# A change to a kernel

A Trainium2 kernel in Tile. Each change is traced through the code before it is run; then its result is given, and at the end why.

## The inputs

From the reference program:

~~~python
D_MODEL = 1024
BATCH = 1
SEQ = 128
DEPTH = 2
DEC_BATCH = 1
DEC_SEQ = 1024
PAST_LEN = 128
GRID_W = 64
HEAD_DIM = 64
N_ATT_HEADS = 4
ATT_WIDTH = N_ATT_HEADS * 2 * HEAD_DIM
N_FOURIER_GROUPS = 4
FOURIER_GROUP_DIM = 64
FOURIER_WIDTH = N_FOURIER_GROUPS * FOURIER_GROUP_DIM
N_GMLP_HEADS = 4
GMLP_HEAD_DIM = 64
GMLP_WIDTH = N_GMLP_HEADS * GMLP_HEAD_DIM
CHUNK = 128
MIX_WIDTH = ATT_WIDTH + FOURIER_WIDTH + GMLP_WIDTH
IN_WIDTH = 4 * ATT_WIDTH + 2 * FOURIER_WIDTH + 3 * GMLP_WIDTH
ROPE_THETA = 10000.0
DEEPNORM_ALPHA = (2.0 * DEPTH) ** 0.25
DEEPNORM_BETA = (8.0 * DEPTH) ** -0.25
LN_EPS = 1e-5
RMS_EPS = 1e-5
BLOCK_Q = 128
kernel_name = 'hybrid_diffattn_fnet_gmlp_flow_step'
_drawn_inputs = setup_inputs
def setup_inputs(seed: int = 0) -> dict:
    key = jax.random.key(seed)
    ks = jax.random.split(key, 20)
    f32 = jnp.float32
    def nrm(k, shape, s):
        return jax.random.normal(k, shape, f32) * s
    return {
        'x_prompt': nrm(ks[0], (BATCH, SEQ, D_MODEL), 1.0),
        'x_sample': nrm(ks[1], (DEC_BATCH, DEC_SEQ, D_MODEL), 1.0),
        'c': nrm(ks[2], (DEC_BATCH, D_MODEL), 1.0),
        'cache_k': nrm(ks[3], (DEC_BATCH, DEPTH, N_ATT_HEADS, PAST_LEN, 2 * HEAD_DIM), 1.0),
        'cache_v': nrm(ks[4], (DEC_BATCH, DEPTH, N_ATT_HEADS, PAST_LEN, 2 * HEAD_DIM), 1.0),
        'c_ctx': nrm(ks[5], (D_MODEL,), 1.0),
        'w_ada': nrm(ks[6], (DEPTH, D_MODEL, 3 * D_MODEL), D_MODEL ** -0.5),
        'b_ada': nrm(ks[7], (DEPTH, 3 * D_MODEL), 0.02),
        'w_in': nrm(ks[8], (DEPTH, D_MODEL, IN_WIDTH), D_MODEL ** -0.5),
        'w_out': nrm(ks[9], (DEPTH, MIX_WIDTH, D_MODEL), DEEPNORM_BETA * MIX_WIDTH ** -0.5),
        'lam_q1': nrm(ks[10], (DEPTH, HEAD_DIM), 0.1),
        'lam_k1': nrm(ks[11], (DEPTH, HEAD_DIM), 0.1),
        'lam_q2': nrm(ks[12], (DEPTH, HEAD_DIM), 0.1),
        'lam_k2': nrm(ks[13], (DEPTH, HEAD_DIM), 0.1),
        'subln_w': 1.0 + nrm(ks[14], (DEPTH, 2 * HEAD_DIM), 0.02),
        'fourier_w': nrm(ks[15], (DEPTH, N_FOURIER_GROUPS, FOURIER_GROUP_DIM, FOURIER_GROUP_DIM), FOURIER_GROUP_DIM ** -0.5),
        'gmlp_ws': nrm(ks[16], (DEPTH, N_GMLP_HEADS, CHUNK, CHUNK), CHUNK ** -0.5),
        'gmlp_bs': nrm(ks[17], (DEPTH, N_GMLP_HEADS, CHUNK), 0.02),
        'ln_g': 1.0 + nrm(ks[18], (DEPTH, D_MODEL), 0.02),
        'ln_b': nrm(ks[19], (DEPTH, D_MODEL), 0.02),
    }
def setup_inputs(seed=0):
    import zlib
    import numpy as np
    out = dict(_drawn_inputs(seed))
    spreads = {}
    factors = {'cache_k': 6.319,
     'cache_v': 5.984,
     'lam_q1': 8.0,
     'lam_k1': 8.0,
     'lam_q2': 5.034,
     'lam_k2': 4.164,
     'subln_w': 8.0,
     'gmlp_bs': 8.0}
    for name, (base, spread) in spreads.items():
        noise = np.random.default_rng([zlib.crc32(name.encode()), seed]).standard_normal(out[name].shape)
        drawn = base * np.exp(spread * noise) if base else spread * noise
        out[name] = __import__('jax').numpy.asarray(drawn.astype(out[name].dtype))
    for name, factor in factors.items():
        out[name] = (out[name] * factor).astype(out[name].dtype)
    return out
~~~

## The kernel

This version passes the check below. Parts that the changes do not touch are left out, as marked.

~~~python
import math
from contextlib import ExitStack
import numpy as np
import concourse.bass as bass
import concourse.tile as tile
from concourse import mybir
from concourse._compat import with_exitstack
F32 = mybir.dt.float32
F32R = mybir.dt.float32r
AF = mybir.ActivationFunctionType
ALU = mybir.AluOpType
AX = mybir.AxisListType
D = 1024
L = 2
H = 4
SEQ_S = 1024
SEQ_P = 128
NT = 9
TOK = 1152
CH = 384
KT = 8
ALPHA = (2.0 * L) ** 0.25
LN_EPS = 1e-5
RMS_EPS = 1e-5
LAM_INIT = [0.8 - 0.6 * math.exp(-0.3 * l) for l in range(L)]
SWAP = [k ^ 16 for k in range(32)]
PACE = 2
SHARE = [0.75, 1.25, 1, 1]
EARLY, LATE = 200, 0
MODS_POOL = (1, 4, 7)
MHEAD = 2
MFILL = 450
TAIL = 4
START_X = (1, 2, 0, 1, 1, 1, 1, 2)
START_W = (0, 0, 1, 2, 0, 0, 0, 0)
H_POOL = ()
AFF = 3
NACT = ()
NEARLY = 6
FILL = [1600, 1500, 1500, 2950]
U_Q, U_K, U_V, U_G, U_F, U_GF, U_U, U_VM, U_GM = 0, 4, 8, 12, 16, 18, 20, 22, 24
X_TAGS = {"wr": ("wraw", "woraw", "wada", "tabr", "mr", "ba"), "z": ("zz", "sh", "gt", "vT", "gmt", "gmg", "fot", "vs", "bd", "pqp", "ws", "kc", "vc", "Pp", "modacc"), "Q": ("Q", "bdr", "wsr", "h32"),
          "sq": ("sq", "wft", "dftp", "msq", "bds", "cb")}
X_BUFS = {"wr": 2, "z": 3, "Q": 2, "sq": 3, "X": 2}
X_TAGS = {n: t for t, names in X_TAGS.items() for n in names}
def f(ap):
    return ap.bitcast(F32)
@with_exitstack
def backbone_step(ctx, tc, xs, xp, cT, w_ada, b_ada, w_in, w_out, ckT, cv, lamv, wf, wsT, bsT,
                  ln_g, ln_b, cst, rope, dft, y_s, y_p, new_k, new_v):
    nc = tc.nc
    pe, dve, act, pool, sp = nc.tensor, nc.vector, nc.scalar, nc.gpsimd, nc.sync
    cp = ctx.enter_context(tc.tile_pool(name="cp", bufs=1))
    hp = ctx.enter_context(tc.tile_pool(name="hp", bufs=1))
    wp = ctx.enter_context(tc.tile_pool(name="wp", bufs=3))
    bp = ctx.enter_context(tc.tile_pool(name="bp", bufs=1))
    st = ctx.enter_context(tc.tile_pool(name="st", bufs=4))
    ps = ctx.enter_context(tc.tile_pool(name="ps", bufs=1, space=bass.MemoryType.PSUM))
    dr = ctx.enter_context(tc.tile_pool(name="dr", bufs=1, space=bass.MemoryType.DRAM))
    def psS(shape=(128, 3, 512), name="S"):
        return ps.tile(list(shape), F32, name=name, tag="S", bufs=2)
    def psM(shape=(128, 512), name="mm"):
        return ps.tile(list(shape), F32, name=name, tag="mm", bufs=2)
    def tW(shape, name="w", dt=F32R):
        return wp.tile(list(shape), dt, name=name, tag="W", bufs=3)
    def tX(shape, name="x", dt=F32):
        tag = X_TAGS.get(name, "X")
        return wp.tile(list(shape), dt, name=name, tag=tag, bufs=X_BUFS[tag])
    def tB(tag, shape, name, dt=F32R):
        return bp.tile(list(shape), dt, name=name, tag=tag, bufs=2)
    def tR(shape=(128, TOK), name="r", dt=F32):
        return bp.tile(list(shape), dt, name=name, tag="R", bufs=3)
    def tP(shape=(128, TOK), name="p", dt=F32):
        return bp.tile(list(shape), dt, name=name, tag="P", bufs=3)
    def tA(shape=(128, 2, NT, 256), name="a", dt=F32R):
        return bp.tile(list(shape), dt, name=name, tag="A", bufs=1)
    def small(shape, name, bufs=3, dt=F32):
        return st.tile(list(shape), dt, name=name, tag=name, bufs=bufs)
    cs = cp.tile([128, 256], F32, name="cs")
    sp.dma_start(cs, cst[:, 0:256])
    ident, onesm = cs[:, 0:128], cs[:, 128:256]
    rp = cp.tile([128, 2, SEQ_S], F32, name="rp")
    epsr = cp.tile([128, 1], F32, name="epsr")
    halfn = cp.tile([128, 1], F32, name="halfn")
    dve.memset(epsr, RMS_EPS)
    dve.memset(halfn, -0.5)
    sel2 = cp.tile([128, 2, 2], F32, name="sel2")
    dve.memset(sel2, 0.0)
    for c in range(2):
        dve.memset(sel2[:, c, c:c + 1], 1.0)
    csil = cp.tile([128, KT, 2], F32, name="csil")
    cb = tX([128, 34], "cb")
    modT = [cp.tile([128, 2, KT, 2], F32, name=f"modT{l}") for l in range(L)]
    gate_d = dr.tile([L, 2, D], F32, name="gate_d")
    x1_d = [dr.tile([128, D], F32, name=f"x1_{t}") for t in range(NT)]
    mix_d = [dr.tile([128, NT, 6, 128], F32, name=f"mix_{l}") for l in range(L)]
    neglam = cp.tile([128, L], F32, name="neglam")
    subs = cp.tile([128, L], F32, name="subs")
    qlo = [cp.tile([128, 2, 128], F32R, name=f"qlo{i}") for i in range(2)]
    qps = [cp.tile([128, 2, 128], F32, name=f"qp{i}") for i in range(2)]
    for t in qlo + qps:
        pool.memset(t if t.dtype == F32 else f(t), 0.0)
    def silu_c():
        sp.dma_start(cb, cT)
        c_in = cb[:, 0:16]
        e = tX([128, KT * 2], "gt")
        t = act.activation(e, c_in, AF.Tanh, scale=0.5)
        with tc.issue_after(t.ins):
            act.preload_act_table_set("natural_log_exp_and_others")
        dve.tensor_scalar(e, e, 0.5, 0.5, op0=ALU.mult, op1=ALU.add)
        c2 = csil.rearrange("p k c -> p (k c)")
        dve.tensor_tensor(c2, c_in, e, op=ALU.mult)
    def small_consts():
        lt = tB("K", [128, 512], "lamt", F32)
        sp.dma_start(lt, lamv.partition_broadcast(128))
        pr = tB("V", [128, 256], "lamp", F32)
        dve.tensor_tensor(pr, lt[:, 0:256], lt[:, 256:512], op=ALU.mult)
        s = tX([128, 4], "gt")
        dve.tensor_reduce(s, pr.rearrange("p (a d) -> p a d", a=4), axis=AX.X, op=ALU.add)
        act.activation(s, s, AF.Exp)
        for l in range(L):
            dve.scalar_tensor_tensor(neglam[:, l:l + 1], s[:, L + l:L + l + 1], -LAM_INIT[l], s[:, l:l + 1],
                                     op0=ALU.add, op1=ALU.subtract)
            dve.tensor_scalar(subs[:, l:l + 1], cb[:, 32 + l:33 + l], -0.5 * (1.0 - LAM_INIT[l]), None, op0=ALU.mult)
    def mods_bias(l, part):
        ba = tX([2, D], "ba")
        sp.dma_start(ba, b_ada[l, part * D:(part + 1) * D].partition_broadcast(2))
        return ba
    def mods_finish(l, part, acc, ba):
        for n in range(2):
            dve.tensor_tensor(ba[:, n * 512:(n + 1) * 512], acc[n], ba[:, n * 512:(n + 1) * 512], op=ALU.add)
        if part == 2:
            sp.dma_start(gate_d[l], ba)
            return
        pt = psM((128, KT, 2), "modt")
        for kt in range(KT):
            pe.transpose(pt[:, kt, :], ba[:, kt * 128:(kt + 1) * 128], ident[0:2, 0:2])
        if part == 1:
            dve.tensor_scalar(modT[l][:, 1], pt, 1.0, None, op0=ALU.add)
        else:
            dve.tensor_copy(modT[l][:, 0], pt)
    def mods(l, part):
        acc = [tX([128, D], "macc") for _ in range(2)]
        for kt in range(KT):
            w = tX([128, D], "wada")
            sp.dma_start(w, w_ada[l, kt * 128:(kt + 1) * 128, part * D:(part + 1) * D])
            for c in range(2):
                k = csil[:, kt, c:c + 1]
                if kt == 0:
                    dve.tensor_scalar(acc[c], w, k, None, op0=ALU.mult)
                elif c == 1 and kt in MODS_POOL:
                    act.activation(w, w, AF.Copy, scale=k)
                    pool.tensor_tensor(acc[c], acc[c], w, op=ALU.add)
                else:
                    dve.scalar_tensor_tensor(acc[c], w, k, acc[c], op0=ALU.mult, op1=ALU.add)
            yield 1000
        ba = mods_bias(l, part)
        mres = psS((2, 2, 512), "mres")
        for n in range(2):
            for c in range(2):
                pe.matmul(mres[:, n], lhsT=sel2[:, c], rhs=acc[c][:, n * 512:(n + 1) * 512], start=c == 0, stop=c == 1)
        mods_finish(l, part, [mres[:, n] for n in range(2)], ba)
        yield 1000
    def norm_stats(src, parts=2):
        bs = small([128, 4, 6], "bns", 2)[:, :parts]
        for i in range(parts):
            dve.bn_stats(bs[:, i], src[:, i * D // parts:(i + 1) * D // parts])
        mv = small([128, 2], "mv")
        dve.bn_aggr(mv, bs)
        rs = small([128, 2], "rs")
        dve.tensor_scalar(rs[:, 0:1], mv[:, 1:2], LN_EPS, None, op0=ALU.add)
        pool.tensor_tensor(rs[:, 1:2], rs[:, 0:1], halfn, op=ALU.pow)
        return mv[:, 0:1], rs[:, 1:2]
    def normalize(dst, src, on_act=False):
        mu, rstd = norm_stats(src)
        if on_act:
            nb = small([128, 1], "nb")
            dve.scalar_tensor_tensor(nb, mu, -1.0, rstd, op0=ALU.mult, op1=ALU.mult)
            act.activation(dst, src, AF.Identity, bias=nb, scale=rstd)
        else:
            dve.tensor_scalar(dst, src, mu, rstd, op0=ALU.subtract, op1=ALU.mult)
    x68 = []
    def load_x0(t):
        if t in (5, 6, 8):
            if t == 6:
                x68.append(tB("K", (128, 2, D), "x0", F32))
            xn = tX((128, D), "x0") if t == 5 else x68[0][:, t // 8]
        else:
            xn = (tR if t % 2 else tP)((128, D), "x0")
        sp.dma_start(xn, xp if t == 8 else xs[t * 128:(t + 1) * 128])
        return xn
    Hc = {}
    def new_h(c):
        Hc[c] = hp.tile([128, 2, KT, CH], F32R, name=f"H{c}", tag=f"H{c}", bufs=1)
    def make_h(l, t, xn):
        cnd = 1 if t == 8 else 0
        c, o = t // 3, (t % 3) * 128
        for half in range(2):
# ... lines 199 to 213 left out
            pool.tensor_tensor(lo, h32, f(hi), op=ALU.subtract)
    def make_h_pair(l, c, kp, xs3, h32):
        if c == 1 and kp % 2 == 0:
            pts = [psM((128, CH), "xt") for _ in range(2)]
# ... lines 218 to 236 left out
    def start(proj):
        raw = [hp.tile([128, 3, KT, 256], F32, name="wa", tag=f"H{c}", bufs=1) for c in (1, 2)]
# ... lines 239 to 244 left out
        def project(q):
            for kt in (2 * q, 2 * q + 1):
                for i in range(3):
                    for n, (a, b) in enumerate(((0, 0), (0, 1), (1, 0))):
                        pe.matmul(z[:, i, :CH], lhsT=proj.w[i][:, a, kt, :], rhs=Hc[0][:, b, kt, :],
                                  start=kt == 0 and n == 0, stop=kt == KT - 1 and n == 2)
# ... lines 251 to 297 left out
        for kp in range(4):
            make_h_pair(0, 2, kp, xn[6:9], h2[:, kp % 2])
    def load_unit(l, u, hi, lo, eng=pool, name="wraw"):
        raw = tX([128, KT, 128], name)
        sp.dma_start(raw, w_in[l, u].rearrange("p (k m) -> p k m", k=KT))
        act.activation(hi, raw, AF.Copy)
        eng.tensor_tensor(lo, raw, f(hi), op=ALU.subtract)
    def load_w128(l, u, name="wraw"):
        w = tW([128, 2, KT, 128], "w128")
        load_unit(l, u, w[:, 0], w[:, 1], name=name)
        return w
    def load_w256(l, u):
        whi, wlo = tW([128, KT, 256], "whi"), tW([128, KT, 256], "wlo")
        for j in range(2):
            load_unit(l, u + j, whi[:, :, j * 128:(j + 1) * 128], wlo[:, :, j * 128:(j + 1) * 128], dve if j else pool)
        return whi, wlo
    def mm_dims(w, c, late=None):
        z = psM((128, CH), "z")
        n = 0
        for kt in range(KT):
            for a, b in ((0, 0), (0, 1), (1, 0)):
                pe.matmul(z, lhsT=w[:, a, kt, :], rhs=Hc[c][:, b, kt, :], start=n == 0, stop=n == 23)
                n += 1
            if kt == 3 and late:
                late()
            yield 486
        return z
    def mm_tok(w, ts):
        z = psM((128, len(ts), 256), "zt")
        for i, t in enumerate(ts):
            c, o = t // 3, (t % 3) * 128
            n = 0
            for kt in range(KT):
                for a in range(2):
                    pe.matmul(z[:, i, :], lhsT=Hc[c][:, a, kt, o:o + 128],
                              rhs=w[0][:, kt, :], start=n == 0, stop=False)
                    n += 1
                yield 218
            for kt in range(KT):
                pe.matmul(z[:, i, :], lhsT=Hc[c][:, 0, kt, o:o + 128],
                          rhs=w[1][:, kt, :], start=False, stop=kt == KT - 1)
                if kt % 2:
                    yield 218
        return z
    def silu_to(dst, z, tmp):
        act.activation(tmp, z, AF.Exp, scale=-1.0)
        act.activation(tmp, tmp, AF.Ln, bias=1.0)
        act.activation(tmp, tmp, AF.Exp, scale=-1.0)
        dve.tensor_tensor(dst, z, tmp, op=ALU.mult)
    def rotate(z, c, scale, dst, prompt):
        n = CH if c < 2 else 256
        zz = tX([128, CH], "zz")
        sh = tX([128, CH], "sh")
        act.activation(zz, z, AF.Copy, scale=scale)
# ... lines 352 to 361 left out
    def split_k(K, sl, src):
        for m, a, b in ((0, 0, 64), (1, 64, 0)):
            act.activation(K[a:a + 64, m, sl], src[a:a + 64], AF.Copy)
            pool.tensor_tensor(K[b:b + 64, m, sl], src[a:a + 64], f(K[a:a + 64, m, sl]), op=ALU.subtract)
    res = {}
    class KUnit:
        def __init__(self, l, h):
            self.u = (l, U_K + h)
            self.l, self.h = l, h
        def begin(self):
            K = self.K = tB("K", [128, 2, TOK], "K")
            kp = self.kp = small([128, 128], "kp", 2)
            kc = tX([128, 128], "kc")
            sp.dma_start(kc, ckT[self.l, self.h])
            split_k(K, slice(SEQ_S, TOK), kc)
            res["k", self.l, self.h] = K, kp
        def chunk(self, c, z):
            r = rotate(z, c, 1.0, None, [(self.kp, slice(0, 128))])
            split_k(self.K, slice(c * CH, c * CH + r.shape[1]), r)
            if c == 2:
                sp.dma_start(new_k[self.l, self.h], self.kp)
    class QUnit:
        def __init__(self, l, h):
            self.u = (l, U_Q + h)
            self.key = ("q", l, h)
        def begin(self):
            self.r, self.p = tR(name="qr"), qps[self.key[2] % 2]
            res[self.key] = self.r, self.p
        def chunk(self, c, z):
            halves = [slice(64 * m, 64 * m + 64) for m in range(2)]
            rotate(z, c, 0.125, self.r, [(self.p[r, m], r) for m, r in enumerate(halves)])
    class VUnit:
        def __init__(self, l, h):
            self.u = (l, U_V + h)
            self.l, self.h = l, h
        def begin(self):
            V = self.V = tB("V", [128, 2, NT, 128], "V")
            self.vp = small([128, 128], "vp", 2)
            vc = tX([128, 128], "vc")
            sp.dma_start(vc, cv[self.l, self.h])
            act.activation(V[:, 0, 8], vc, AF.Copy)
            pool.tensor_tensor(V[:, 1, 8], vc, f(V[:, 0, 8]), op=ALU.subtract)
            res["v", self.l, self.h] = V, self.vp
        def chunk(self, c, z):
            vT = tX([128, CH], "vT")
            act.activation(vT, z, AF.Copy)
            return lambda: self.turn(c, vT)
        def turn(self, c, vT):
            V = self.V
            pt = psM((128, 3, 128), "vt")
            for j in range(3):
                pe.transpose(pt[:, j], vT[:, j * 128:(j + 1) * 128], ident)
            n = 3 if c < 2 else 2
            sl = slice(3 * c, 3 * c + n)
            act.activation(V[:, 0, sl], pt[:, :n], AF.Copy)
            if c == 2:
                act.activation(self.vp, pt[:, 2], AF.Copy)
                sp.dma_start(new_v[self.l, self.h], self.vp)
            dve.tensor_tensor(V[:, 1, sl], pt[:, :n], f(V[:, 0, sl]), op=ALU.subtract)
    class GUnit:
        def __init__(self, l, u, key):
            self.u = (l, u)
            self.key = key
        def begin(self):
            self.gs = res[self.key] = tR(name="gs")
        def chunk(self, c, z):
            silu_to(self.gs[:, c * CH:(c + 1) * CH], z, tX([128, CH], "gt"))
    finished = set()
    class Units:
        def __init__(self, units):
            self.units, self.w, self.loaded = units, {}, 0
        def load_to(self, i, name="wraw"):
            while self.loaded <= min(i, len(self.units) - 1):
                self.w[self.loaded] = load_w128(*self.units[self.loaded].u, name)
                self.loaded += 1
        def gen(self, which, together=False, chunks=(0, 1, 2)):
            late = None
            for g in ([which] if together else [[i] for i in which]):
                self.load_to(g[-1])
                if chunks[0] == 0:
                    for i in g:
                        self.units[i].begin()
                for c in chunks:
                    for i in g:
                        z = yield from mm_dims(self.w[i], c, late)
                        with tc.high_priority(offset=LATE):
                            late = self.units[i].chunk(c, z)
                        if c == chunks[0] and i == g[0]:
                            self.load_to(g[-1] + 1)
                        yield 0
                for i in g if chunks[-1] == 2 else ():
                    del self.w[i]
                    finished.add(self.units[i].u)
            if late:
                late()
    class Stream:
        def __init__(self, *gens):
            self.gens, self.debt = list(gens), 0.0
        def fill(self, ns):
            self.debt += ns
            while self.gens and self.debt > 0:
                try:
                    self.debt -= next(self.gens[0])
                except StopIteration:
                    self.gens.pop(0)
            if not self.gens:
                self.debt = 0.0
        def until(self, *units):
            while self.gens and not finished.issuperset(units):
                self.debt = 0.0
                self.fill(1)
        def drain(self):
            self.fill(float("inf"))
            self.debt = 0.0
    def softmax_diff(l, p1, p2, zz, name):
        rz = small([128, 2], "rz")
        dve.reciprocal(rz, zz)
        pool.tensor_scalar(p2, p2, rz[:, 1:2], neglam[:, l:l + 1], op0=ALU.mult, op1=ALU.mult)
        return dve.scalar_tensor_tensor(p1, p1, rz[:, 0:1], p2, op0=ALU.mult, op1=ALU.add)
    def square_o(o, n):
        sq = tX([128, 256], "sq")
        act.activation(sq[:, :n], o, AF.Square)
        return sq
    def finish_o(l, o, ms, sq, n, gs, sl):
        pe.matmul(ms, lhsT=onesm, rhs=sq[:, :n], start=True, stop=True)
        dve.scalar_tensor_tensor(gs[:, sl], o, subs[:, l:l + 1], gs[:, sl], op0=ALU.mult, op1=ALU.mult)
        m = tX([128, 256], "msq")[:, :n]
        act.activation(m, ms, AF.Identity, bias=epsr)
        act.activation(sq[:, :n], m, AF.Ln)
        act.activation(sq[:, :n], sq[:, :n], AF.Exp, scale=-0.5)
        pool.tensor_tensor(m, m, sq[:, :n], op=ALU.mult)
        pool.tensor_tensor(m, m, sq[:, :n], op=ALU.mult)
        pool.tensor_tensor(gs[:, sl], gs[:, sl], sq[:, :n], op=ALU.mult)
        dve.scalar_tensor_tensor(gs[:, sl], m, 3.0, gs[:, sl], op0=ALU.subtract, op1=ALU.mult)
    class Head:
        def __init__(self, l, h):
            self.l, self.h = l, h
            (self.K, self.kp), (self.qr, self.qp) = (res.pop((n, l, h)) for n in "kq")
        def begin_values(self):
            (self.V, self.vp), self.gs = (res.pop((n, self.l, self.h)) for n in "vg")
        def pack(self, p):
            qr, qs = self.qr, slice(p * 256, p * 256 + 256)
            Q = self.Q = tX([128, 2, 256], "Q", F32R)
            act.activation(Q[0:64, 0], qr[0:64, qs], AF.Copy)
            act.activation(Q[64:128, 0], qr[0:64, qs], AF.Copy)
            act.activation(Q[64:128, 1], qr[64:128, qs], AF.Copy)
            act.activation(Q[0:64, 1], qr[64:128, qs], AF.Copy)
            return Q
        def low(self, i, Q):
            ql = slice((i % 2) * 128, (i % 2) * 128 + 128)
            for m in range(2):
                r = slice(64 * m, 64 * m + 64)
                pool.tensor_tensor(qlo[i % 2][r, m], self.qr[r, i * 128:(i + 1) * 128], f(Q[r, m, ql]), op=ALU.subtract)
        def score(self, Q, i, m, zz):
            S, K = psS(), self.K
            ql = slice((i % 2) * 128, (i % 2) * 128 + 128)
            for e, q in enumerate((Q[:, m, ql], qlo[i % 2][:, m])):
                for n in range(3):
                    pe.matmul(S[:, n, :CH], lhsT=q, rhs=K[:, m, n * CH:(n + 1) * CH], start=e == 0, stop=e == 1)
            nm = small([128, 1], "nm", 4)
            dve.tensor_reduce(nm, S[:, :, :CH], axis=AX.XY, op=ALU.max, negate=True)
            P = tP(name="P")
            act.activation(P.rearrange("p (c k) -> p c k", c=3), S[:, :, :CH], AF.Exp, bias=nm,
                           accum_out=zz[:, m:m + 1])
            return P
        def transpose(self, i, a):
            if i % 2 == 0:
                self.A = tA()
            T = psS((128, 3, 4, 128), "T")
            ql = slice((i % 2) * 128, (i % 2) * 128 + 128)
            for kt in range(NT):
                pe.transpose(T[:, kt // 3, kt % 3, :], a[:, kt * 128:(kt + 1) * 128], ident)
            hi = self.A[:, 0, :, ql].rearrange("p (c k) q -> p c k q", c=3)
            lo = self.A[:, 1, :, ql].rearrange("p (c k) q -> p c k q", c=3)
            act.activation(hi, T[:, :, 0:3], AF.Copy)
            dve.tensor_tensor(lo, T[:, :, 0:3], f(hi), op=ALU.subtract)
        def values(self, p):
            pv = psS((128, 2, 256), "pv")
            for kt in range(NT):
                for e, (a, b) in enumerate(((0, 0), (0, 1), (1, 0))):
                    pe.matmul(pv[:, 0, :], lhsT=self.V[:, a, kt, :], rhs=self.A[:, b, kt, :],
                              start=kt == 0 and e == 0, stop=kt == 8 and e == 2)
            sq = square_o(pv[:, 0], 256)
            return lambda: finish_o(self.l, pv[:, 0], pv[:, 1], sq, 256, self.gs, slice(p * 256, (p + 1) * 256))
        def store(self):
            sp.dma_start(mix_d[self.l][:, :, self.h, :], self.gs.rearrange("p (t k) -> p t k", t=NT))
        def prompt(self):
            l = self.l
            nm = small([128, 2], "nmp", 2)
            zz = small([128, 2], "zzp", 2)
            P = tX([128, 2, 128], "Pp")
            for m in range(2):
                S = psM((128, 128), "sp")
                pe.matmul(S, lhsT=self.qp[:, m], rhs=self.kp, start=True, stop=True)
                dve.tensor_reduce(nm[:, m:m + 1], S, axis=AX.X, op=ALU.max, negate=True)
                act.activation(P[:, m], S, AF.Exp, bias=nm[:, m:m + 1], accum_out=zz[:, m:m + 1])
                yield 0.5 * PACE
            softmax_diff(l, P[:, 0], P[:, 1], zz, "p")
            yield 0.5 * PACE
            pt = psM((128, 128), "atp")
            pe.transpose(pt, P[:, 0], ident)
            aT = P[:, 1]
            act.activation(aT, pt, AF.Copy)
            yield 0.5 * PACE
            pv = psM((128, 2, 128), "pvp")
            pe.matmul(pv[:, 0], lhsT=self.vp, rhs=aT, start=True, stop=True)
            sq = square_o(pv[:, 0], 128)
            yield 0.5 * PACE
            finish_o(l, pv[:, 0], pv[:, 1], sq, 128, self.gs, slice(SEQ_S, TOK))
    def attention(l, fill):
        hd = Qn = None
        turn = None
        done = None
        side = Stream()
        for n in range(8 * H + 2):
            h, i = min(n // 8, H - 1), n % 8
            if n < 8 * H:
                if i == 0:
                    fill.until((l, U_K + h), (l, U_Q + h), (l, U_V + h))
                    hd = Head(l, h)
                    Qn = hd.pack(0)
                    hd.low(0, Qn)
                if i % 2 == 0:
                    Q = Qn
                zz = small([128, 2], "zz2", 4)
                with tc.high_priority(offset=EARLY):
                    p1 = hd.score(Q, i, 0, zz)
                if i < 7:
                    hd.low(i + 1, Qn)
                with tc.high_priority(offset=EARLY):
                    side.fill(1)
                yield h, 0
                with tc.high_priority(offset=EARLY):
                    p2 = hd.score(Q, i, 1, zz)
                if i % 2 == 0 and i < 6:
                    Qn = hd.pack(i // 2 + 1)
                with tc.high_priority(offset=EARLY):
                    side.fill(1)
                yield h, 1
            if done:
                if done[1] == 0:
                    fill.until((l, U_G + done[0].h))
                    done[0].begin_values()
                with tc.high_priority(offset=EARLY):
                    finish = done[0].values(done[1])
                with tc.high_priority(offset=EARLY):
                    side.fill(1)
                yield h, 2
                with tc.high_priority(offset=EARLY):
                    finish()
                if done[1] == 0:
                    side.gens.append(done[0].prompt())
                if done[1] == 3:
                    with tc.high_priority(offset=EARLY):
                        side.drain()
                    done[0].store()
                done = None
            if turn:
# ... lines 620 to 623 left out
                    done = th, ti // 2
                turn = None
                with tc.high_priority(offset=EARLY):
                    side.fill(1)
                yield h, 3
            if n < 8 * H:
                with tc.high_priority(offset=EARLY):
                    softmax_diff(l, p1, p2, zz, "s")
                turn = hd, i, p1
    TG = [[0, 1], [2, 3], [4, 5], [6, 7], [8]]
    def local_u(l):
        ug = res["u", l] = tB("V", [128, NT, 256], "ug", F32)
        w = load_w256(l, U_U)
        for ts in TG:
            z = yield from mm_tok(w, ts)
            act.activation(ug[:, ts[0]:ts[-1] + 1], z, AF.Copy)
        w = load_w256(l, U_GM)
        for ts in TG:
            z = yield from mm_tok(w, ts)
            t = tX([128, 2, 256], "gmt")[:, :len(ts)]
            g = tX([128, 2, 256], "gmg")[:, :len(ts)]
            silu_to(g, z, t)
            sl = ug[:, ts[0]:ts[-1] + 1]
            pool.tensor_tensor(sl, sl, g, op=ALU.mult)
    def local_vm(l):
        vm = res["vm", l] = tB("K", [128, NT, 256], "vm", F32)
        w = load_w256(l, U_VM)
        for ts in TG:
            z = yield from mm_tok(w, ts)
            n = len(ts) * H
            v = vm[:, ts[0]:ts[-1] + 1]
            act.activation(v, z, AF.Copy)
            mv = small([128, 2 * H, 2], "mvv", 2)
            rs = small([128, 2 * H], "rsv", 2)
            for i in range(n):
                b6 = small([128, 6], "b6", 4)
                dve.bn_stats(b6, v[:, i // H, (i % H) * 64:(i % H) * 64 + 64])
                dve.bn_aggr(mv[:, i], b6)
            dve.tensor_scalar(rs[:, :n], mv[:, :n, 1], LN_EPS, None, op0=ALU.add)
            pool.tensor_tensor(rs[:, :n], rs[:, :n], halfn.to_broadcast([128, n]), op=ALU.pow)
            yield 0
            for i in range(n):
                sl = v[:, i // H, (i % H) * 64:(i % H) * 64 + 64]
                dve.tensor_scalar(sl, sl, mv[:, i, 0:1], rs[:, i:i + 1], op0=ALU.subtract, op1=ALU.mult)
    def local_f(l):
        ff = [tX((128, 4, 256), "ff") for _ in range(2)]
        fp = [small([128, 128], n, 2) for n in ("vp", "kp")]
        res["f", l] = ff, fp
        w = load_w256(l, U_F)
        for ts in TG:
            z = yield from mm_tok(w, ts)
            t = ts[0] % 4
            if ts[0] == 8:
                for j in range(2):
                    act.activation(fp[j], z[:, 0, j * 128:(j + 1) * 128], AF.Copy)
            else:
                act.activation(ff[ts[0] // 4][:, t:t + 2], z, AF.Copy)
    def local_gmlp(l):
        ug, vm = (res.pop((n, l)) for n in ("u", "vm"))
        bs = small([128, H], "bs", 1)
        sp.dma_start(bs, bsT[l])
        vr = tA((128, 2, NT, 256), "vr")
        for j in range(2):
            cj = slice(j * 128, (j + 1) * 128)
            ws = tX([128, 2, 128], "ws")
            sp.dma_start(ws, wsT[l, :, 2 * j:2 * j + 2])
            wsr = tX([128, 2, 2, 128], "wsr", F32R)
            split(wsr[:, 0], wsr[:, 1], ws)
            split(vr[:, 0, :, cj], vr[:, 1, :, cj], vm[:, :, cj], dve if j else pool)
            mg = tP((128, NT, 128), "mg")
            for hh in range(2):
                h = 2 * j + hh
                ch = slice(h * 64, (h + 1) * 64)
                for t0, t1 in ((0, 5), (5, 9)):
                    s = psS((128, t1 - t0, 64), "sg")
                    for n, (a, b) in enumerate(((0, 0), (0, 1), (1, 0))):
                        pe.matmul(s, lhsT=wsr[:, a, hh, :], rhs=vr[:, b, t0:t1, ch], start=n == 0, stop=n == 2)
                    dve.scalar_tensor_tensor(mg[:, t0:t1, hh * 64:(hh + 1) * 64], s, bs[:, h:h + 1],
                                             ug[:, t0:t1, ch], op0=ALU.add, op1=ALU.mult)
                    yield 400
            mt = tP((128, NT, 128), "mt")
            pt = psS((128, 3, 4, 128), "mtt")
            for t in range(NT):
                pe.transpose(pt[:, t // 3, t % 3], mg[:, t], ident)
            act.activation(mt.rearrange("p (a t) k -> p a t k", a=3), pt[:, :, 0:3], AF.Copy)
            sp.dma_start(mix_d[l][:, :, 4 + j, :], mt)
            yield 1000
    def split(hi, lo, src, eng=None):
        act.activation(hi, src, AF.Copy)
        (eng or pool).tensor_tensor(lo, src, f(hi), op=ALU.subtract)
    def fourier_weights(l, j):
        wt = tX([128, 64], "wft")
        sp.dma_start(wt, wf[l, j])
        bd = tX([128, 2, 128], "bd")
        pool.memset(bd, 0.0)
        pw = psS((128, 2, 64), "pw")
        bds = tX([128, 2, 128], "bds")
        sp.dma_start(bds, cst[:, 256:512].rearrange("p (q k) -> p q k", q=2))
        for q in range(2):
            pe.matmul(pw[:, q], lhsT=bds[:, q], rhs=wt, start=True, stop=True)
        for g in range(2):
            r = slice(64 * g, 64 * g + 64)
            dve.tensor_copy(bd[r, :, 64 * g:64 * g + 64], pw[r])
        bdr = tX([128, 2, 2, 128], "bdr", F32R)
        split(bdr[:, 0], bdr[:, 1], bd)
        return bdr
    def fourier_tables(l, eo, tab):
        for hf in range(2):
            raw = tX((128, 2, 512), "tabr")
            sp.dma_start(raw, dft[eo, hf].rearrange("p (a n) -> p a n", a=2))
            sl = slice(2 * hf, 2 * hf + 2)
            split(tab[0][:, sl], tab[1][:, sl], raw, dve if hf else pool)
    PASSES = ((0, 0), (0, 1), (1, 0))
    def fourier_prepare(l):
        ff, fp = res.pop(("f", l))
        tab = {1: (tB("K", [128, 4, 512], "tabk"), tB("V", [128, 4, 512], "tabv"))}
        fourier_tables(l, 1, tab[1])
        yield 0
        fo, bdr = [], []
        for j in range(2):
            cj = slice(j * 128, (j + 1) * 128)
            w = tW((128, 4, 4, 128), "fo")
            fo.append(w)
            for eo, op in ((1, ALU.subtract), (0, ALU.add)):
                t = tX((128, 4, 128), "fot")
                dve.tensor_tensor(t, ff[0][:, :, cj], ff[1][:, :, cj], op=op)
                split(w[:, 2 * eo], w[:, 2 * eo + 1], t, pool if eo else dve)
            yield 0
        for j in range(2):
            bdr.append(fourier_weights(l, j))
            yield 0
        ta = tA((128, 2, 4, 512), "taba")
        tab[0] = ta[:, 0], ta[:, 1]
        fourier_tables(l, 0, tab[0])
        res["four", l] = fo, bdr, tab, fp
        yield 0
    def local_fourier(l):
        gsf = [res.pop(("gf", l, j)) for j in range(2)]
        fo, bdr, tab, fp = res.pop(("four", l))
        dftp = tX((128, 256), "dftp")
        sp.dma_start(dftp, cst[:, 512:768])
        for j in range(2):
            cj = slice(j * 128, (j + 1) * 128)
            w, bd = fo[j], bdr[j]
            PQ = tW((128, 2, 2, 2, 256), "PQ")
            F = res["F", l, j] = tR(name="F")
# ... lines 770 to 803 left out
            U = uv[:, 0].rearrange("p (e k) -> p e k", e=2)
# ... lines 805 to 812 left out
    def load_w_out(l):
        wo = {}
        def load(kt, hi, lo):
            raw = tX((128, D), "woraw")
            sp.dma_start(raw, w_out[l, kt * 128:(kt + 1) * 128, :])
            split(hi, lo, raw, dve if kt in (1, 2, 3) else pool)
            wo[kt] = hi, lo
# ... lines 820 to 822 left out
        h2 = hp.tile([128, 6, D], F32R, name="wo2", tag="H2", bufs=1)
# ... lines 824 to 829 left out
    MIX = (0, 1, 2, 3, 6, 7, 4, 5)
    def load_mix(l, t, first=False):
        mr = tX((128, 6, 128), "mr0" if first else "mr")
        sp.dma_start(mr, mix_d[l][:, t])
        mx = hp.tile([128, 2, KT, 128], F32R, name="mx0", tag="H1", bufs=1) if first else tW((128, 2, KT, 128), "mx")
        split(mx[:, 0, 0:6], mx[:, 1, 0:6], mr, dve if t == 8 else pool)
        return mx
    def out_proj(l, wo, mx):
        gate = tR((128, D), "gate")
        ln = tB("K", [128, 2, D], "ln", F32)
        lng, lnb = ln[:, 0], ln[:, 1]
        sp.dma_start(gate, gate_d[l, 0:1, :].partition_broadcast(128))
        sp.dma_start(lng, ln_g[l:l + 1].partition_broadcast(128))
        sp.dma_start(lnb, ln_b[l:l + 1].partition_broadcast(128))
        F = [res.pop(("F", l, j)) for j in range(2)]
        for t in (0, 1, 2, 3, 4, 5, 8, 6, 7):
# ... lines 846 to 855 left out
            for n in range(nc_):
                z = psM((128, w), "y")
                ns = slice(n * w, (n + 1) * w)
                i = 0
                for k, kt in enumerate(MIX):
                    for a, b in PASSES:
                        pe.matmul(z, lhsT=mx[:, a, k, :], rhs=wo[kt][b][:, ns], start=i == 0, stop=i == 23)
                        i += 1
                dve.tensor_tensor(r[:, ns], z, gate[:, ns], op=ALU.mult)
# ... lines 865 to 868 left out
            if last:
                mu, rstd = norm_stats(r, nc_)
                for ns in (slice(0, 512), slice(512, D)):
                    dve.scalar_tensor_tensor(r[:, ns], r[:, ns], mu, lng[:, ns], op0=ALU.subtract, op1=ALU.mult)
                for ns in (slice(0, 512), slice(512, D)):
                    dve.scalar_tensor_tensor(r[:, ns], r[:, ns], rstd, lnb[:, ns], op0=ALU.mult, op1=ALU.add)
                    sp.dma_start(y_s[t * 128:(t + 1) * 128, ns], r[:, ns])
                continue
            normalize(r, r, on_act=True)
            pool.tensor_tensor(r, r, lng, op=ALU.mult)
            dve.tensor_tensor(r, r, lnb, op=ALU.add)
            if l + 1 < L:
                sp.dma_start(x1_d[t], r)
                normalize(x, r, on_act=True)
                if t // 3 not in Hc:
                    new_h(t // 3)
                make_h(l + 1, t, x)
            else:
                sp.dma_start(y_p if t == 8 else y_s[t * 128:(t + 1) * 128], r)
    def projection(l):
        units = []
        for h in range(H):
            units += [KUnit(l, h), VUnit(l, h), QUnit(l, h), GUnit(l, U_G + h, ("g", l, h))]
        return Units(units)
    silu_c()
    proj = projection(0)
    start(proj)
    for l in range(L):
        if l:
            proj = projection(l)
        fill = Stream(proj.gen(range(0, 3), together=True, chunks=(0, 1, 2) if l else (2,)), proj.gen(range(3, 4 * H)),
                      local_vm(l), local_u(l), local_f(l))
        extra = [mods(l, 2)] + ([mods(l + 1, 0), mods(l + 1, 1)] if l + 1 < L else [])
        extra = Stream(*extra)
        with tc.manual_schedule(engines={mybir.EngineType.PE}):
            for n, (h, step) in enumerate(attention(l, fill)):
                fill.fill(FILL[h] * SHARE[step])
                if h >= MHEAD:
                    extra.fill(MFILL)
        extra.drain()
        fill.drain()
        post = Stream(local_gmlp(l), fourier_prepare(l))
        fill.gens.append(Units([GUnit(l, U_GF + j, ("gf", l, j)) for j in range(2)]).gen(range(2)))
        fill.fill(1000)
        while fill.gens:
            post.fill(700)
            fill.fill(1500)
        post.drain()
        Hc.clear()
        Stream(local_fourier(l)).drain()
        out_proj(l, load_w_out(l), load_mix(l, 0, first=True))
def _constants():
    g = np.arange
    cst = np.zeros((128, 768), np.float32)
    cst[:, 0:128] = np.eye(128)
    cst[:, 128:256] = 1.0 / 128
    a = 2 * np.pi * (np.outer(g(64), g(64)) % 64) / 64
    for i in range(2):
        s = slice(64 * i, 64 * i + 64)
        cst[s, 256 + 64 * i:320 + 64 * i] = np.cos(a)
        cst[s, 384 + 64 * i:448 + 64 * i] = -np.sin(a)
    a = 2 * np.pi * (np.outer(g(128), g(128)) % 128) / 128
    cst[:, 512:640] = np.cos(a) / math.sqrt(128 * 64)
    cst[:, 640:768] = np.sin(a) / math.sqrt(128 * 64)
    inv = (np.float32(10000.0) ** (-g(16, dtype=np.float32) / np.float32(16))).astype(np.float32)
    tok = g(SEQ_S)
    rope = np.zeros((128, 2, SEQ_S), np.float32)
    for p in range(128):
        ax, half, fr = (p % 64) // 32, (p % 32) // 16, p % 16
# ... lines 938 to 952 left out
def kernel(**inputs):
# ... lines 954 to 977 left out
    }
    outs = {"y_s": (SEQ_S, D), "y_p": (SEQ_P, D), "new_k": (L, H, 128, SEQ_P), "new_v": (L, H, SEQ_P, 128)}
    arrays = {f"in_{k}_dram": np.ascontiguousarray(v) for k, v in arrays.items()}
    nc = bacc.Bacc("TRN2", target_bir_lowering=False, num_devices=1, dynamic_dma_scratch_size=1024)
    args = [nc.dram_tensor(k, v.shape, mybir.dt.from_np(v.dtype), kind="ExternalInput").ap()
            for k, v in arrays.items()]
    args += [nc.dram_tensor(f"out_{k}_dram", s, F32, kind="ExternalOutput").ap() for k, s in outs.items()]
# ... lines 985 to 990 left out
~~~

## The check

Each version is built for the chip and then run in the instruction-level simulator with its race detector on. The run must end, and the outputs must be finite and agree with the reference within bounds. A version can fail by a data race, a semaphore race, a deadlock, NaN or inf, wrong values, a read of memory that it has not written, or a refusal by the build. The simulator fills memory that was never written with NaN and refuses most reads of bytes that still belong to an earlier tile. Tile gives a tile its slot at its first write; tiles of one tag take their slots in the order in which the code first writes them, while other ready work may be reordered; a deadlock over slots is found when the kernel is built. The race detector takes semaphore waits and drains, with what follows from them, as order. Queue order serves between TensorE's matmuls and transposes, except in the row-tile case below; on another engine it does not order a compute instruction's write after an earlier compute instruction's read, whatever the distance. It also counts as data races, when nothing orders them, two engines on one PSUM bank and 32-partition quadrant, reads included; two matmuls from different row tiles of one tiling mode into one bank and quadrant; and two Pool instructions in which different Q7 cores both read or both write the same 16 partitions, the cores being counted from each operand's start partition. A wait on an engine's compute instruction covers its earlier compute instructions. Most reads of SBUF or PSUM bytes last written under another tensor's name are refused, padding included.

## Change 1, to the kernel above

~~~diff
--- before.py
+++ after.py
@@ -28,8 +28,8 @@
 SHARE = [0.75, 1.25, 1, 1]
 EARLY, LATE = 200, 0
 MODS_POOL = (1, 4, 7)
-MHEAD = 2
-MFILL = 450
+MHEADS = (0, 1)
+MFILL = 480
 TAIL = 4
 START_X = (1, 2, 0, 1, 1, 1, 1, 2)
 START_W = (0, 0, 1, 2, 0, 0, 0, 0)
@@ -37,9 +37,9 @@
 AFF = 3
 NACT = ()
 NEARLY = 6
-FILL = [1600, 1500, 1500, 2950]
+FILL = [2450, 2450, 1600, 1700]
 U_Q, U_K, U_V, U_G, U_F, U_GF, U_U, U_VM, U_GM = 0, 4, 8, 12, 16, 18, 20, 22, 24
-X_TAGS = {"wr": ("wraw", "woraw", "wada", "tabr", "mr", "ba"), "z": ("zz", "sh", "gt", "vT", "gmt", "gmg", "fot", "vs", "bd", "pqp", "ws", "kc", "vc", "Pp", "modacc"), "Q": ("Q", "bdr", "wsr", "h32"),
+X_TAGS = {"wr": ("wraw", "woraw", "wada", "tabr", "mr", "ba"), "z": ("zz", "sh", "gt", "vT", "gmt", "gmg", "fot", "vs", "bd", "pqp", "ws", "kc", "vc", "Pp", "modacc", "vg", "fg"), "Q": ("Q", "bdr", "wsr", "h32"),
           "sq": ("sq", "wft", "dftp", "msq", "bds", "cb")}
 X_BUFS = {"wr": 2, "z": 3, "Q": 2, "sq": 3, "X": 2}
 X_TAGS = {n: t for t, names in X_TAGS.items() for n in names}
@@ -93,6 +93,8 @@
     modT = [cp.tile([128, 2, KT, 2], F32, name=f"modT{l}") for l in range(L)]
     gate_d = dr.tile([L, 2, D], F32, name="gate_d")
     x1_d = [dr.tile([128, D], F32, name=f"x1_{t}") for t in range(NT)]
+    f_d = [dr.tile([128, NT, 256], F32, name=f"f_{l}") for l in range(L)]
+    vm_d = [dr.tile([128, NT, 256], F32, name=f"vm_{l}") for l in range(L)]
     mix_d = [dr.tile([128, NT, 6, 128], F32, name=f"mix_{l}") for l in range(L)]
     neglam = cp.tile([128, L], F32, name="neglam")
     subs = cp.tile([128, L], F32, name="subs")
@@ -646,12 +648,11 @@
             sl = ug[:, ts[0]:ts[-1] + 1]
             pool.tensor_tensor(sl, sl, g, op=ALU.mult)
     def local_vm(l):
-        vm = res["vm", l] = tB("K", [128, NT, 256], "vm", F32)
         w = load_w256(l, U_VM)
         for ts in TG:
             z = yield from mm_tok(w, ts)
             n = len(ts) * H
-            v = vm[:, ts[0]:ts[-1] + 1]
+            v = tX([128, 2, 256], "vg")[:, :len(ts)]
             act.activation(v, z, AF.Copy)
             mv = small([128, 2 * H, 2], "mvv", 2)
             rs = small([128, 2 * H], "rsv", 2)
@@ -665,19 +666,26 @@
             for i in range(n):
                 sl = v[:, i // H, (i % H) * 64:(i % H) * 64 + 64]
                 dve.tensor_scalar(sl, sl, mv[:, i, 0:1], rs[:, i:i + 1], op0=ALU.subtract, op1=ALU.mult)
-    def local_f(l):
+            sp.dma_start(vm_d[l][:, ts[0]:ts[-1] + 1], v)
+    def load_vm(l):
+        vm = res["vm", l] = tB("K", [128, NT, 256], "vm", F32)
+        sp.dma_start(vm, vm_d[l])
+        yield 0
+    def load_f(l):
         ff = [tX((128, 4, 256), "ff") for _ in range(2)]
         fp = [small([128, 128], n, 2) for n in ("vp", "kp")]
+        for i in range(2):
+            sp.dma_start(ff[i], f_d[l][:, 4 * i:4 * i + 4])
+            sp.dma_start(fp[i], f_d[l][:, 8, i * 128:(i + 1) * 128])
         res["f", l] = ff, fp
+        yield 0
+    def local_f(l):
         w = load_w256(l, U_F)
         for ts in TG:
             z = yield from mm_tok(w, ts)
-            t = ts[0] % 4
-            if ts[0] == 8:
-                for j in range(2):
-                    act.activation(fp[j], z[:, 0, j * 128:(j + 1) * 128], AF.Copy)
-            else:
-                act.activation(ff[ts[0] // 4][:, t:t + 2], z, AF.Copy)
+            fg = tX([128, 2, 256], "fg")[:, :len(ts)]
+            act.activation(fg, z, AF.Copy)
+            sp.dma_start(f_d[l][:, ts[0]:ts[-1] + 1], fg)
     def local_gmlp(l):
         ug, vm = (res.pop((n, l)) for n in ("u", "vm"))
         bs = small([128, H], "bs", 1)
@@ -896,14 +904,15 @@
     for l in range(L):
         if l:
             proj = projection(l)
-        fill = Stream(proj.gen(range(0, 3), together=True, chunks=(0, 1, 2) if l else (2,)), proj.gen(range(3, 4 * H)),
-                      local_vm(l), local_u(l), local_f(l))
+        fill = Stream(proj.gen(range(0, 3), together=True, chunks=(0, 1, 2) if l else (2,)),
+                      proj.gen(range(3, 7)), local_f(l), proj.gen(range(7, 11)), local_vm(l),
+                      proj.gen(range(11, 4 * H)), load_vm(l), load_f(l), local_u(l))
         extra = [mods(l, 2)] + ([mods(l + 1, 0), mods(l + 1, 1)] if l + 1 < L else [])
         extra = Stream(*extra)
         with tc.manual_schedule(engines={mybir.EngineType.PE}):
             for n, (h, step) in enumerate(attention(l, fill)):
                 fill.fill(FILL[h] * SHARE[step])
-                if h >= MHEAD:
+                if h in MHEADS:
                     extra.fill(MFILL)
         extra.drain()
         fill.drain()
~~~

### Trace

1. The diff, in order.
 - `MHEAD = 2` becomes `MHEADS = (0, 1)` and `MFILL` 450 becomes 480: this moves when `extra` (`mods`) is emitted (tags wr, X, S, mm).
 - `FILL` becomes `[2450, 2450, 1600, 1700]`: the emission pace of the projection work beside attention.
 - `X_TAGS` puts `vg` and `fg` in tag z (3 buffers).
 - New DRAM tiles `f_d` and `vm_d`.
 - `local_vm` works in a `vg` tile and stores it. `load_vm` reads it back into a K tile.
 - `local_f` stores `fg`. `load_f` reads it into two `ff` tiles (tag X) and two small tiles.
 - The `fill` stream is split: units 3..6, `local_f`, units 7..10, `local_vm`, units 11..15, `load_vm`, `load_f`, `local_u`.
 - `extra.fill` runs only in heads 0 and 1.

2. New DRAM tiles: who writes before the read? `TG` covers tiles 0..8, so the five `dma_start(vm_d[l][:, ts[0]:ts[-1] + 1], v)` cover all nine, as do those to `f_d`. `load_f` reads 0..3, 4..7 and 8. Every read follows in code under the same tile name, so Tile tracks the dependence. Shapes agree: `[128, len(ts), 256]`, and `[128, 128]` for `fp`. DMAs touch only SBUF and DRAM, which is legal.

3. In-place use of `vg`: the Copy writes `v`, `bn_stats` reads it, and `tensor_scalar` rewrites it after a `yield 0`. One tile of 2 KiB lives through this. z has three slots, and nothing in that chain needs a later PE instruction. This closes.

4. W slots (3) at the splits. While unit 6 runs its first chunk, `self.load_to(g[-1] + 1)` loads unit 7. `load_w256` in `local_f` then takes two more. Live are unit 7, `whi` and `wlo`: three. The slots of units 5 and 6 are freed by matmuls already emitted. The split before `local_vm` has the same form with units 9, 10 and 11. No cycle.

5. X slots (2): can `ff` block `macc`? Head 0 has 26 yields (n=0 gives 2, n=1 gives 3, then 3 and 4 alternately) and head 1 has 28, 54 in all, so `extra` gets 54*480 = 25920. In layer 0 the last call of the third `mods` comes at 26000, so it falls to `extra.drain()`. Its `macc` tiles therefore hold X while `load_f` is emitted. Their release needs only the later `mres` matmuls, and no PE instruction before those reads `ff`. The `ff` DMAs wait and nothing cycles.

6. mm slots: `psM` has `bufs=2`. `mm_dims` keeps one `z` open through all its yields. `prompt` opens `pvp` and yields before `finish_o`, whose `pe.matmul(ms, ...)` writes and whose later ops read that same tile. `VUnit.turn` opens `vt` inside the next `mm_dims` at `if kt == 3 and late`, with `z` open. Can all three be live at once?

7. When is `pvp` open? For head h, the turn of i=1 sets `done` at n=8h+2. At n=8h+3 the prompt is appended after `finish()`. Each `side.fill(1)` runs one step, since each yield costs 0.5*PACE = 1.
 - n=8h+3, after the turn: step 1.
 - n=8h+4: steps 2 and 3 after the scores, step 4 (`atp`) after the turn.
 - n=8h+5, after the first score: step 5 opens `pvp`, then `yield h, 0`.
 - The fill after the second score is step 6, which finishes it.

 So the open window is one yield, n=8h+5 step 0, with `fill.fill(FILL[h] * 0.75)`. (The turn's lines 620 to 623 are left out; `done = th, ti // 2` is printed, and completion on odd `ti` follows from `transpose` filling `A` by pairs.)

8. Position of the fill stream, layer 0. The `until` at n=0 finishes K0, V0 and Q0 and runs one step of G0, leaving debt at -485. Counting P from the start of unit 3, calls run while P < B, with B = 1 plus the fills. One chunk is 8*486 = 3888 and one unit 11664. `local_f` is 9*(8+4)*218 = 23544. Starts: G0 0, K1 11664, V1 23328, Q1 34992, `local_f` 46656, G1 70200, K2 81864, V2 93528, Q2 105192.

9. Head 0. Before n=5 the shares sum to 2+3+3+4+3 = 15, so B = 36751, and the window ends at 38588.5. The last `vt` of V1 is emitted in Q1 chunk 0, kt 3, in the call at P = 34992 + 3*486 = 36450. That is below 36751, so it falls in the fill before the window, by 301. Head 0 escapes.

10. Head 1. Head 0 gave 26 shares. No later `until` resets the debt: at n=8, B = 63701 is past Q1's end at 46656, and at n=11, B = 93101 is past G1's end at 81864. Shares for n=8..12 are 3+4+3+4+3 = 17. Before the window B = 43*2450 + 1 = 105351, and in the window it grows by 1837.5 to 107188.5.
 - Before the window, the call at 105192 runs: Q2 chunk 0, kt 0, which opens `z`. P becomes 105678.
 - `side.fill` then opens `pvp`.
 - In the window, calls at 105678 (kt 1), 106164 (kt 2) and 106650 (kt 3) run. The last has `late` set by V2 chunk 2, because `late = self.units[i].chunk(c, z)` returned the lambda, and V2 and Q2 are in one generator. It emits `pe.transpose(pt[:, j], ...)` into a third `psM` tile.

11. Does anything free a slot? `z` is released only after kt 4..7 and the `rotate` reads. `pvp` is released only after the `ms` matmul of step 6. Both PE instructions are emitted after the `vt` transposes. The loop is inside `tc.manual_schedule(engines={mybir.EngineType.PE})`, so PE keeps code order, and PE cannot pass the transposes. The `vt` tile waits for a slot that only later PE instructions free: a cycle over slots.

12. Did the old numbers meet this? With 1600 and 1500 and contiguous units, head 0's window is 24001..25201, inside V1 chunk 0. In heads 1 and 2 an `until` resets B to just after Q ends, and the window begins 17*1500 = 25500 later, at 2172 into the next V's chunk 0, ending at 3297. The first `vt` is at 3888 + 1458. The old pace always missed it, so the rule in step 11 agrees with the passing kernel.

13. `modt` also uses mm: the second `mods` reaches it at yield 36 (17280 > 17000), which is n=10 step 3, outside the window. The third reaches it in the drain. Both close.

14. Weighing: the new DRAM round trips, W and X all close. The new pace and split put V2's last `vt` between `pvp` and its finish in layer 0, head 1, with `z` open and two mm slots. It depends on code order alone and not on run timing, so the build should report a slot deadlock before any values exist. The remaining doubt is how `manual_schedule` treats PE order.

Verdict before the run: it deadlocks (chance of passing: 8 in 100).

### Result

The version deadlocked.

~~~text
DeadlockException: Deadlock detected!
Tile bs_12471 (needed by I-12472, InstDMACopy from kernel.py::692) is waiting for a slot of tag 'bs' (without tag= or offset=, a tile's tag is its name) of pool 'st' (bufs=1); all of that tag's slots are held by bs_5774.
Tile ff_4761 (needed by I-4765, InstDMACopy from kernel.py::678) is waiting for a slot of tag 'X' of pool 'wp' (bufs=2); all of that tag's slots are held by macc_2542, macc_2543.
Tile wada_3039 (needed by I-3040, InstDMACopy from kernel.py::148) is waiting for a slot of tag 'wr' of pool 'wp' (bufs=2); all of that tag's slots are held by wraw_3028, wraw_3032.
Tile wlo_3027 (needed by I-3031, InstTensorTensor from kernel.py::306) is waiting for a slot of tag 'W' of pool 'wp' (bufs=3); all of that tag's slots are held by w128_2654, w128_2879, whi_3026.
Tile vt_2827 (needed by I-2828, InstMatmult from kernel.py::415) is waiting for a slot of tag 'mm' of pool 'ps' (bufs=2); all of that tag's slots are held by pvp_2814, z_2792.
If the tiles on a line above must be live at the same time, raise bufs= for their tag or give some of them another tag.
  line 994, in kernel: with tile.TileContext(nc, schedule_with_timeline_sim=True) as tc:
~~~

## Trying a fix

Steps 10 and 11 found this fault. In the mm line, vt_2827 is the transpose tile of V2, and pvp_2814 and z_2792 are the prompt and Q2 tiles holding both slots. A repair must keep pvp from staying open over a yield, at whatever pace FILL sets.

~~~diff
--- before.py
+++ after.py
@@ -569,5 +569,4 @@
             pe.matmul(pv[:, 0], lhsT=self.vp, rhs=aT, start=True, stop=True)
             sq = square_o(pv[:, 0], 128)
-            yield 0.5 * PACE
             finish_o(l, pv[:, 0], pv[:, 1], sq, 128, self.gs, slice(SEQ_S, TOK))
     def attention(l, fill):
~~~

Now pvp is opened, squared and finished in one side.fill(1), so no projection transpose falls between and z plus one mm tile suffice in both layers. The ms matmul waits only for the Square. Hidden faults remain possible: ug needs the V slot that head 2 frees at n=25, while local_u starts about when that iteration ends. The counts for tags R, K and V also close, though with narrow margins, and some rest on left-out lines. Chance of passing: 85 in 100.

The patched version passed the check.

The run confirms that `pvp` opened and finished in one `side.fill(1)` leaves no slot cycle and no second fault; the patched version was not run on a chip. It cures the fault and keeps the whole change. The projection matmuls that stood between the Square and the `ms` matmul are still issued, but no longer between those two. The repair need not be this one, though the try says that it must: code that kept the `vt` transposes out of that yield would break the same cycle. `values` still holds its `S` tile over a yield, and would need the same care if `fill` or `extra` kept more `S` tiles open there. The forecast's tag counts rest partly on left-out lines, as it says.

## Why change 1 failed

The deciding rule is that a tile waits for a slot of its tag; it is in the message. The other half, that PE keeps code order, comes from `tc.manual_schedule` in the code. An open tile whose release needs a later PE instruction must therefore not leave a yield behind it in which `fill` may need its slot. Before the change, only the pace of `FILL` and the contiguous units kept the `vt` transposes out of that yield.

On a chip. The build stops while the instructions are being ordered, so no program exists and nothing reaches a chip.

The trace in hindsight. The forecast was right, by the real cause, and steps 10 and 11, which decided it, hold. Step 10 leaves out a fourth call in the window, at 107136 (kt 4), which is still below 107188.5. So the call with `late` is not the last one, but the transposes still come before `ms`.

The counts of 26 and 28 yields, 93101 at n=11, the escape of head 0 by 301, and the old window of 24001 to 25201 all recount. The window of 2172 to 3297 in step 12 drops the 1 that step 8 counts in B; it is 2173 to 3298, which changes nothing.

The result settles step 14's doubt about how `manual_schedule` treats PE. Step 7 relied on left-out lines of the turn for when `done` is set. Step 5 foresaw `macc` holding X; the message shows it, likely as a consequence. The trace did not count tags R, K and V; the patched version passed with them unchanged.

To carry over. When a change alters the pace at which two generators are interleaved under a manually ordered engine, list the tiles each keeps open across a yield. Check whether all slots of a tag can be held by tiles whose release needs a later instruction of that engine, while an earlier one waits for a slot of that tag.
